# A change to a kernel

A Trainium2 kernel in raw Bass. Each change is traced through the code before it is run; then its result is given, and at the end why.

## The inputs

From the reference program:

~~~python
D_MODEL = 1024
BATCH = 1
SEQ = 512
DEPTH = 2
N_MIXERS = 2
HEAD_DIM = 64
V_DIM = 2 * HEAD_DIM
N_HEADS = D_MODEL // V_DIM
QK_WIDTH = N_HEADS * 2 * HEAD_DIM
V_WIDTH = N_HEADS * V_DIM
ROT_DIM = HEAD_DIM // 4
ROPE_THETA = 500000.0
Q_BLOCK = 128
CONV_WIDTH = 3
CONV_DIM = D_MODEL
D_FF = 4 * D_MODEL
EPS = 1e-6
N_ATTN = (DEPTH + 1) // 2
N_CONV = DEPTH // 2
N_A_LAYERS = DEPTH // 2
N_B_LAYERS = DEPTH - N_A_LAYERS
DN_ALPHA = (2 * DEPTH) ** 0.25
DN_BETA = (8 * DEPTH) ** -0.25
SSD_EXPAND = 2
SSD_D_INNER = SSD_EXPAND * D_MODEL
SSD_HEAD_DIM = 64
SSD_N_HEADS = SSD_D_INNER // SSD_HEAD_DIM
SSD_N_GROUPS = 8
SSD_HEADS_PER_GROUP = SSD_N_HEADS // SSD_N_GROUPS
SSD_D_STATE = 128
SSD_CONV = 4
SSD_CHUNK = 128
SSD_GN = SSD_N_GROUPS * SSD_D_STATE
SSD_CONV_DIM = SSD_D_INNER + 2 * SSD_GN
SSD_IN_DIM = 2 * SSD_D_INNER + 2 * SSD_GN + SSD_N_HEADS
SSD_DT_MIN = 0.001
SSD_DT_MAX = 0.1
MLA_N_HEADS = D_MODEL // 128
MLA_Q_RANK = 384
MLA_KV_RANK = 256
MLA_NOPE = 128
def setup_inputs(seed=0):
    out = dict(first_inputs(seed))
    for name, value in second_inputs(seed + 1).items():
        if name != "x":
            out[name + "_2"] = value
    return out
def setup_inputs(seed=0):
    import zlib
    import numpy as np
    out = dict(_drawn_inputs(seed))
    spreads = {}
    factors = {'attn_lambda_q2': 8.0,
     'norm_mlp_post': 3.092,
     'ssd_conv_b_2': 8.0,
     'ssd_D_2': 8.0,
     'ssd_norm_g_2': 8.0,
     'kv_norm_g_2': 8.0,
     'kv_up_k_2': 3.083,
     'q_down_proj_2': 2.676,
     'q_norm_g_2': 8.0,
     'q_up_proj_2': 2.731,
     'ffn_conv_b_2': 6.678}
    for name, (base, spread) in spreads.items():
        noise = np.random.default_rng([zlib.crc32(name.encode()), seed]).standard_normal(out[name].shape)
        drawn = base * np.exp(spread * noise) if base else spread * noise
        out[name] = __import__('jax').numpy.asarray(drawn.astype(out[name].dtype))
    for name, factor in factors.items():
        out[name] = (out[name] * factor).astype(out[name].dtype)
    return out
~~~

## The kernel

This version passes the check below. Parts that the changes do not touch are left out, as marked.

~~~python
import math
from contextlib import ExitStack, contextmanager
import numpy as np
import concourse.bass as bass
from concourse import mybir
F32 = mybir.dt.float32
F32R = mybir.dt.float32r
I32 = mybir.dt.int32
ACT = mybir.ActivationFunctionType
ALU = mybir.AluOpType
AX_X = mybir.AxisListType.X
P = 128
T = 512
TB = T // P
D = 1024
DT_ = D // P
HEADS = 8
NEG = -float(2 ** 100)
SEED = 8
# ... lines 20 to 26 left out
EPS = 1e-6
# ... lines 28 to 32 left out
SSD_H = 32
HPG = 4
PD = 64
# ... lines 36 to 44 left out
TRI_W = (512, 512, 256)
# ... lines 46 to 61 left out
class Stage:
    def __init__(self, name, iters, slabs, ring):
        self.name, self.iters, self.slabs, self.ring = name, iters, slabs, ring
        self.first = None
# ... lines 66 to 68 left out
    def end(self):
        return self.first + len(self.slabs) * self.iters
class Slab:
    def __init__(self, slot, k, width, source, use, freed):
        self.slot, self.k, self.width, self.source, self.use, self.freed = slot, k, width, source, use, freed
def loop(eng, n, start=0):
    return range(start, n)
SECTIONS = ("attention", "mlp 0", "conv", "mlp 1", "ssd", "ffn 0", "mla", "ffn 1")
def program(nc, a, out, sections=SECTIONS):
    ctx = ExitStack()
    V, NV = vector_columns()
    C, NC = constant_columns()
# ... lines 81 to 88 left out
    hh = sb("hh", [P, DT_, T], F32R)
    hl = sb("hl", [P, DT_, T], F32R)
# ... lines 91 to 97 left out
    tmp = sb("tmp", [P, 6, T])
# ... lines 99 to 102 left out
    ps = ctx.enter_context(nc.psum_tensor("ps", [P, 8, T], F32))
    ident, ones = con[:, C["ident"]:C["ident"] + P], con[:, C["ones"]:C["ones"] + P]
# ... lines 105 to 112 left out
    gather = cb[:, 2, :]
    r_two, r_four, r_sum = fac[:, 0:4], fac[:, 4:8], fac[:, 8:12]
    lam2 = sm[:, 61:63]
    def new(name):
        return ctx.enter_context(nc.semaphore(name))
    class s:
        landed = [new(f"landed{k}") for k in range(RING)]
        hi_done = new("hi_done")
# ... lines 121 to 126 stand in the diff
        bank_free = new("bank_free")
        const_in = new("const_in")
        x_in = new("x_in")
        const_r = new("const_r")
        stat_in = new("stat_in")
        stat_used = new("stat_used")
# ... lines 133 to 141 left out
        acc_done = new("acc_done")
        out_done = new("out_done")
        squared = new("squared")
        hid_hi = new("hid_hi")
        hid_lo = new("hid_lo")
        conv_read = new("conv_read")
# ... lines 148 to 188 left out
        ot_lo = new("ot_lo")
# ... lines 190 to 200 left out
        decay_done = new("decay_done")
# ... lines 202 to 204 left out
        w_lo = new("w_lo")
# ... lines 206 to 216 left out
        sc_conv = new("sc_conv")
# ... lines 218 to 230 left out
        z_silu = new("z_silu")
# ... lines 232 to 236 left out
        m_out_lo = new("m_out_lo")
# ... lines 238 to 341 left out
    for st in stream:
        st.first = len(slabs)
# ... lines 344 to 360 left out
    class Split:
        def __init__(self):
            self.hi_next = self.lo_next = 0
# ... lines 364 to 370 left out
        def lo(self, pool, end):
            while self.lo_next < min(end, len(slabs)):
                slab = slabs[self.lo_next]
                pool.wait_ge(s.hi_done, self.lo_next + 1)
                w = slice(0, slab.k * slab.width)
                pool.tensor_tensor(wl[:, slab.slot, w], stg[:, slab.slot, w], wh[:, slab.slot, w].bitcast(F32),
                                   ALU.subtract).then_inc(s.lo_done, 1)
                self.lo_next += 1
    split = Split()
    def lead(st):
        return LEAD - RING + st.ring
    def hi_after(act, st, pos, i):
        split.hi(act, st.at(pos, i) + 1 + lead(st))
    def lo_after(pool, st, pos, i):
        split.lo(pool, st.at(pos, i) + 1 + lead(st))
    def lo_stage(pool, st):
        split.lo(pool, st.end + lead(st))
    def wait_product(eng, st, pos, i):
        eng.wait_ge(s.multiplied, st.at(pos, i) + 1)
# ... lines 390 to 393 left out
    def multiply(pe, st, pos, i, po, xh, xl, x0, col0=0, m=P, first=True, last=True, signal=True, ready=None):
        slab = slabs[st.at(pos, i)]
        slot, k, width = slab.slot, slab.k, slab.width
        pe.wait_ge(s.lo_done, st.at(pos, i) + 1)
        for j in range(k):
            if ready:
                ready(j)
            c = j * width + col0
            end = product(pe, po, wh[:, slot, c:c + m], wl[:, slot, c:c + m], xh[:, x0 + j, :], xl[:, x0 + j, :],
# ... lines 403 to 409 stand in the diff
            h.ready(pe, j)
            for pos, po in parts:
                slot, width = slabs[st.at(pos, i)].slot, slabs[st.at(pos, i)].width
                w = slice(j * width, j * width + po.shape[0])
# ... lines 414 to 421 stand in the diff
        tallies[name] = tallies.get(name, 0) + n
        return tallies[name] - n
    class Dense:
        def __init__(self, st, xh, xl, parts, ready, kind, gather=None, from_parts=False):
            self.gather, self.from_parts = gather, from_parts
            self.st, self.xh, self.xl, self.parts, self.ready, self.kind = st, xh, xl, parts, ready, kind
            self.tiles = len(st.slabs) // parts
            self.ring = min(self.tiles, 4)
            self.bank = 4 if parts > 1 or self.tiles > 4 else 0
            self.before = acc_before[0]
            acc_before[0] += self.tiles * st.iters
            self.g0 = tally("gathered", DT_ + 1) if gather else 0
            self.sq0 = tally("acc_sq", DT_) if gather == "squares" else 0
        def tensor(self, pe):
            st = self.st
            for i in loop(pe, st.iters):
                for t in range(self.tiles):
                    pe.wait_ge(s.acc_done, self.tiles * i + (SEED + self.before + t - self.ring + 1))
                    x0 = 0
                    for q in range(self.parts):
                        pos = t * self.parts + q
                        multiply(pe, st, pos, i, ps[:, self.bank + t % self.ring, :], self.xh, self.xl, x0, first=q == 0,
                                 last=q == self.parts - 1,
                                 ready=(lambda j, x0=x0: self.ready(pe, x0 + j)) if t == 0 else None)
                        x0 += st.slabs[pos][0]
        def scalar(self, act):
            st = self.st
            for i in loop(act, st.iters):
                for t in range(self.tiles):
                    hi_after(act, st, (t + 1) * self.parts - 1, i)
                    if self.gather == "squares":
                        j = self.tiles * i + t
                        act.wait_ge(s.acc_done, j + (SEED + self.before + 1))
                        act.wait_ge(s.gathered, j + (SEED + self.g0))
                        act.activation(tmp[:, 4 + t % 2, :], tile(acc, j), ACT.Square).then_inc(s.acc_sq, 1)
        def vector(self, dve):
            st = self.st
            if self.gather:
                dve.memset(gather, 0.0).then_inc(s.gathered, 1)
            for i in loop(dve, st.iters):
                for t in range(self.tiles):
                    wait_product(dve, st, (t + 1) * self.parts - 1, i)
                    j = self.tiles * i + t
                    m, po = tile(acc, j), ps[:, self.bank + t % self.ring, :]
                    if self.kind == "copy":
                        dve.tensor_copy(m, po).then_inc(s.acc_done, 1)
                    elif self.kind == "add":
                        dve.tensor_tensor(m, m, po, ALU.add).then_inc(s.acc_done, 1)
                    elif self.from_parts:
                        dve.scalar_tensor_tensor(m, tile(hh, j).bitcast(F32), DN_ALPHA, po, ALU.mult,
                                                 ALU.add).then_inc(s.half_sum, 1)
                        dve.wait_ge(s.half_sum, j + 1)
                        dve.scalar_tensor_tensor(m, tile(hl, j).bitcast(F32), DN_ALPHA, m, ALU.mult,
                                                 ALU.add).then_inc(s.acc_done, 1)
                    else:
                        dve.scalar_tensor_tensor(m, tile(xT, j), DN_ALPHA, po, ALU.mult,
                                                 ALU.add).then_inc(s.acc_done, 1)
                    if self.gather:
                        if self.gather == "squares":
                            dve.wait_ge(s.acc_sq, j + (self.sq0 + 1))
                            src = tmp[:, 4 + t % 2, :]
                        else:
                            dve.wait_ge(s.acc_done, j + (SEED + self.before + 1))
                            src = m
                        dve.wait_ge(s.gathered, j + (SEED + self.g0 + 1))
# ... lines 487 to 493 stand in the diff
    tiles_before = [0]
    hidden_before = [0]
    class Up:
        def __init__(self, st, h, norm):
            self.norm = norm
            self.st, self.h, self.tiles = st, h, 4
            self.before = tiles_before[0]
            tiles_before[0] += self.tiles * st.iters
            self.hid = hidden_before[0]
            hidden_before[0] += self.tiles * st.iters
            self.sq = squares_before[0]
            squares_before[0] += self.tiles * st.iters
# ... lines 506 to 517 stand in the diff
                    wait_product(act, self.st, t, i)
                    act.wait_ge(s.squared, 4 * i + (SEED + self.sq + t - 1))
                    act.activation(tmp[:, t % 2, :], ps[:, t, :], ACT.Relu).then_inc(s.bank_free, 1)
                    hi_after(act, self.st, t, i)
# ... lines 522 to 530 stand in the diff
                                      ALU.mult).then_inc(s.squared, 1)
                    dve.wait_ge(s.hid_hi, 4 * i + (self.hid + t + 1))
                    dve.tensor_tensor(tile(bl, 4 * i + t), tmp[:, 2 + t % 2, :],
                                      tile(bh, 4 * i + t).bitcast(F32), ALU.subtract).then_inc(s.hid_lo, 1)
        def gpsimd(self, pool):
            lo_stage(pool, self.st)
# ... lines 537 to 539 left out
    class Reduction:
        count = 0
        stats = 0
        pows = 0
        def __init__(self, n, width, eps, bank, squares=True, gathered=None, factor=False):
            self.gathered, self.factor = gathered, factor
            self.n, self.scale, self.eps, self.bank, self.squares = n, 1.0 / width, eps, bank, squares
            self.r, self.s0, self.p = Reduction.count, Reduction.stats, Reduction.pows
            self.q0 = Reduction.sq
            Reduction.count += 1
            Reduction.stats += n
            Reduction.pows += squares
            Reduction.sq += n * (not gathered)
        sq = 0
        def square(self, act, j, src):
            act.wait_ge(s.stat_used, SEED + self.s0 + j - 1)
# ... lines 556 to 562 stand in the diff
                src = tmp[:, 4 + j % 2, :]
            for b in range(TB):
                end = pe.matmul(ps[:, 7, b:b + 1], src[:, b * P:(b + 1) * P], ones[:, 0:1],
                                start=j == 0 and b == 0, stop=j == self.n - 1, skip_group_check=True)
            end.then_inc(s.stat_used, 1)
        def tensor(self, pe):
            for j in range(self.n):
                self.stat(pe, j)
            self.spread(pe)
        def spread(self, pe):
            pe.wait_ge(s.diag_done, self.r + 1)
            pe.matmul(ps[:, self.bank, :], ones, diag[:], start=True, stop=True).then_inc(s.bc_done, 1)
        def vector(self, dve):
            dve.wait_ge(s.stat_used, SEED + self.s0 + self.n)
# ... lines 577 to 596 left out
            dve.tensor_tensor(diag[:].rearrange("p (b t) -> p b t", b=TB),
                              ident.rearrange("p (a t) -> p a t", a=1).to_broadcast([P, TB, P]),
                              r.rearrange("p (b a) -> p b a", a=1).to_broadcast([P, TB, P]),
                              ALU.mult).then_inc(s.diag_done, 1)
        def gpsimd(self, pool):
            if self.squares:
                pool.wait_ge(s.var_done, self.r + 1)
# ... lines 604 to 625 stand in the diff
            self.link(dve)
        def square_of(self, dve):
            dve.tensor_tensor(r_four, r_two, r_two, ALU.mult).then_inc(s.factor_done, 1)
# ... lines 629 to 647 stand in the diff
            self.h = tally("h", DT_)
        def ready(self, pe, k):
            pe.wait_ge(s.h_lo, self.h + k + 1)
    class PreNorm:
        def __init__(self, gain, layer, waits):
            self.gain, self.layer, self.waits = gain, layer, waits
            self.red = Reduction(DT_, D, EPS, 4)
            self.h, self.new = tally("h", DT_), tally("h_new", DT_)
        def scalar(self, act):
            for j in range(DT_):
                self.waits(act, j)
                self.red.square(act, j, xT[:, j, :])
            for j in range(DT_):
                act.wait_ge(s.h_new, self.new + j + 1)
                act.activation(hh[:, j, :], acc[:, j, :], ACT.Copy).then_inc(s.h_hi, 1)
        def tensor(self, pe):
            self.red.tensor(pe)
        def vector(self, dve):
            self.red.vector(dve)
            self.red.ready(dve)
            def low(j):
                dve.wait_ge(s.h_hi, self.h + j + 1)
                dve.tensor_tensor(hl[:, j, :], acc[:, j, :], hh[:, j, :].bitcast(F32),
                                  ALU.subtract).then_inc(s.h_lo, 1)
            for j in range(DT_):
                self.waits(dve, j)
                dve.scalar_tensor_tensor(acc[:, j, :], xT[:, j, :], v(self.gain, self.layer * DT_ + j),
                                         ps[:, 4, :], ALU.mult, ALU.mult).then_inc(s.h_new, 1)
                if j > 0:
                    low(j - 1)
            low(DT_ - 1)
        def gpsimd(self, pool):
            self.red.gpsimd(pool)
        def ready(self, pe, k):
            pe.wait_ge(s.h_lo, self.h + k + 1)
    class PostNorm:
        def __init__(self, gain, layer, dense, then=None, factor=None):
            self.gain, self.layer, self.dense = gain, layer, dense
            self.red = Reduction(1, D, EPS, 6, gathered=dense, factor=factor)
            self.then = then()
            self.n = tally("norm", DT_)
            self.x = tally("x", DT_)
        def scalar(self, act):
            if self.then:
                for j in range(DT_):
                    self.done(act, j)
                    g = v(self.then.gain, self.then.layer * DT_ + j) if self.then.gain else 1.0
                    act.activation(hh[:, j, :], xT[:, j, :], ACT.Copy, scale=g).then_inc(s.h_hi, 1)
                    if self.then.gain:
                        self.then.square(act, j, xT[:, j, :])
            split.hi(act, split.hi_next + (2 if self.then.gain else 1))
        def tensor(self, pe):
            self.red.tensor(pe)
        def vector(self, dve):
            self.red.vector(dve)
            self.red.ready(dve)
            def add(j):
                dve.wait_ge(s.normed, self.n + j + 1)
                dve.tensor_tensor(xT[:, j, :], xT[:, j, :], acc[:, j, :], ALU.add).then_inc(s.x_new, 1)
            def low(j):
                dve.wait_ge(s.h_hi, self.then.h + j + 1)
                if self.then.gain:
                    dve.scalar_tensor_tensor(hl[:, j, :], xT[:, j, :], v(self.then.gain, self.then.layer * DT_ + j),
                                             hh[:, j, :].bitcast(F32), ALU.mult, ALU.subtract).then_inc(s.h_lo, 1)
                else:
                    dve.tensor_tensor(hl[:, j, :], xT[:, j, :], hh[:, j, :].bitcast(F32),
                                      ALU.subtract).then_inc(s.h_lo, 1)
            for j in range(DT_ + 1):
                if j < DT_:
                    dve.scalar_tensor_tensor(acc[:, j, :], acc[:, j, :], v(self.gain, self.layer * DT_ + j),
                                             ps[:, 6, :], ALU.mult, ALU.mult).then_inc(s.normed, 1)
                if j > 0 and self.then:
                    low(j - 1)
                if j < DT_:
# ... lines 722 to 728 stand in the diff
    SCORED = {3: (1, 2), 2: (6, 6), 0: (6, 6), 1: (8, 8)}
    MAXED = {3: 1, 2: 3, 0: 3, 1: 4}
    SCORE = {(c, 3): (c, 0) for c in range(2)} | {(c, 2): (2 + c, 0) for c in range(2)}
    SCORE |= {(c, 0): (2 + c, 384) for c in range(2)} | {(c, 1): (4, 256 * c) for c in range(2)}
    POFF = {0: 0, 1: 128, 2: 384, 3: 768}
    def attended(eng_transpose, src, done):
        for kt in (0, 1, 3, 2):
            bank, off = TRI[kt]
            for b in range(kt, TB):
                end = eng_transpose(ps[:, bank, off + (b - kt) * P:off + (b - kt + 1) * P],
                                    src[:, POFF[b] + kt * P:POFF[b] + (kt + 1) * P], ident)
            if kt != 1:
                end.then_inc(done, 1)
    class DiffAttention:
        V_, Q_, K_, A_ = 8, 9, 10, 11
        cos, sin = cb[:, 0, :], cb[:, 1, :]
        prob = [acc[:, 2:5, :].rearrange("p a t -> p (a t)"), acc[:, 5:8, :].rearrange("p a t -> p (a t)")]
        def __init__(self, st, h):
            self.st, self.h = st, h
        def project(self, pe, h, c):
            multiply(pe, self.st, c, h, ps[:, 5 + c, :], hh, hl, 0)
        def scores(self, pe, h):
            pe.wait_ge(s.qk_lo, 2 * h + 2)
            for b in ORDER:
                for c in range(2):
                    bank, off = SCORE[c, b]
                    n, q0 = (b + 1) * P, b * P
# ... lines 756 to 760 left out
                    product(pe, ps[:, bank, off:off + n],
                            bh[rows, self.Q_, q0:q0 + P], bl[rows, self.Q_, q0:q0 + P],
# ... lines 763 to 768 left out
        def values(self, pe, h):
            pe.wait_ge(s.at_lo, 3 * h + 3)
            for b in range(TB):
                for kt in range(b + 1):
# ... lines 773 to 775 left out
                    end = product(pe, ps[:, 4, b * P:(b + 1) * P], bh[:, self.A_ + t, w], bl[:, self.A_ + t, w],
                                  bh[:, self.V_, k], bl[:, self.V_, k], kt == 0, kt == b)
            end.then_inc(s.pv_done, 1)
# ... lines 779 to 782 left out
        def turn_v(self, pe, h):
            pe.wait_ge(s.raw_done, 3 * h + 3)
            for b in range(TB):
                end = pe.transpose(ps[:, 7, b * P:(b + 1) * P], tmp[:, 2, b * P:(b + 1) * P], ident)
            end.then_inc(s.vt_done, 1)
        def out_transposed(self, pe, h, v_head):
            pe.wait_ge(s.v_lo, v_head + 1)
            pe.wait_ge(s.o_norm, h + 1)
            for b in range(TB):
                end = pe.transpose(ps[:, 7, b * P:(b + 1) * P], tmp[:, 5, b * P:(b + 1) * P], ident)
            end.then_inc(s.ot_done, 1)
        def tensor(self, pe):
# ... lines 795 to 797 left out
            def body(h, before):
# ... lines 799 to 805 left out
                if before:
                    pe.wait_ge(s.ot_lo, h + SEED)
# ... lines 808 to 819 left out
            pe.wait_ge(s.ot_lo, SEED + HEADS - 1)
# ... lines 821 to 905 left out
        def out_norm(self, dve, h):
            dve.wait_ge(s.o_sq, 4 * h + 4)
            dve.tensor_scalar(ovar, oss, 1.0 / P, EPS, ALU.mult, ALU.add).then_inc(s.o_var, 1)
# ... lines 909 to 929 left out
        def out_lo(self, dve, h):
            dve.wait_ge(s.ot_hi, h + 1)
            dve.scalar_tensor_tensor(tile(bl, h), ps[:, 7, :], subg, tile(bh, h).bitcast(F32),
                                     ALU.mult, ALU.subtract).then_inc(s.ot_lo, 1)
# ... lines 934 to 965 left out
        def ready(self, pe, k):
            pe.wait_ge(s.ot_lo, SEED + k + 1)
    class ShortConv:
        r, r_squared = cb[:, 0, :], cb[:, 1, :]
        def __init__(self, st, h):
            self.st, self.h = st, h
            self.hid = hidden_before[0]
            hidden_before[0] += DT_
        def tensor(self, pe):
            def tiles(i, u):
# ... lines 976 to 986 stand in the diff
        def scalar(self, act):
            for i in loop(act, 4):
                for u in range(2):
                    if i == 0 and u == 0:
                        self.h.red.ready(act)
                        act.activation(self.r, ps[:, 6, :], ACT.Copy).then_inc(s.conv_factor, 1)
                        act.activation(self.r_squared, ps[:, 6, :], ACT.Square).then_inc(s.conv_factor, 1)
# ... lines 994 to 1000 left out
        def vector(self, dve):
            self.h.red.vector(dve)
# ... lines 1003 to 1029 left out
    class LayerNorm:
        def __init__(self, gain, bias, layer, dense, last=False):
            self.gain, self.bias, self.layer, self.last = gain, bias, layer, last
            self.mean = Reduction(1, D, 0.0, 5, squares=False, gathered=dense)
            self.var = Reduction(DT_, D, LN_EPS, 6)
            self.cen, self.n, self.x = tally("centered", DT_), tally("norm", DT_), tally("ln_x", DT_)
            self.h = 0 if last else tally("h", DT_)
# ... lines 1037 to 1039 left out
        def scalar(self, act):
# ... lines 1041 to 1043 left out
            for j in range(DT_):
                act.wait_ge(s.normed, self.n + j + 1)
                b = v(self.bias, self.layer * DT_ + j)
                if not self.last:
                    act.activation(hh[:, j, :], acc[:, j, :], ACT.Identity, bias=b).then_inc(s.h_hi, 1)
                act.activation(xT[:, j, :], acc[:, j, :], ACT.Identity, bias=b).then_inc(s.ln_x, 1)
            split.hi(act, split.hi_next + RING - LEAD)
        def vector(self, dve):
            self.mean.vector(dve)
            self.mean.ready(dve)
            for j in range(DT_):
                dve.tensor_tensor(acc[:, j, :], acc[:, j, :], ps[:, 5, :], ALU.subtract).then_inc(s.centered, 1)
            self.var.vector(dve)
            self.var.ready(dve)
            def low(j):
                dve.wait_ge(s.h_hi, self.h + j + 1)
                dve.scalar_tensor_tensor(hl[:, j, :], acc[:, j, :], v(self.bias, self.layer * DT_ + j),
                                         hh[:, j, :].bitcast(F32), ALU.add, ALU.subtract).then_inc(s.h_lo, 1)
            for j in range(DT_):
                dve.scalar_tensor_tensor(acc[:, j, :], acc[:, j, :], v(self.gain, self.layer * DT_ + j),
                                         ps[:, 6, :], ALU.mult, ALU.mult).then_inc(s.normed, 1)
                if j > 0 and not self.last:
                    low(j - 1)
            if not self.last:
                low(DT_ - 1)
# ... lines 1069 to 1072 left out
        def done(self, eng, j):
            eng.wait_ge(s.ln_x, self.x + j + 1)
        def ready(self, pe, k):
            pe.wait_ge(s.h_lo, self.h + k + 1)
    class GatedUp:
        def __init__(self, st, layer, tile0, h):
            self.fresh = tile0 == 0
            self.st, self.w0, self.b0, self.h = st, layer * 3 * 2 * FFN_T + tile0, layer * 2 * FFN_T + tile0, h
            self.before = tally("ffn_bank", 4 * st.iters)
            self.n = tally("ffn_tiles", 2 * st.iters)
            self.hid = hidden_before[0]
            hidden_before[0] += 2 * st.iters
        def taps(self, n, tap, i, u):
            return v("ffn_w", 2 * i + (self.w0 + tap * 2 * FFN_T + n * FFN_T + u))
        def tensor(self, pe):
            if self.fresh:
                pe.wait_ge(s.conv_read, SEED + self.before)
                multiply_together(pe, self.st, [(t, ps[:, t, :]) for t in range(4)], 0, self.h)
            for i in loop(pe, self.st.iters, int(self.fresh)):
                for t in range(4):
                    pe.wait_ge(s.conv_read, 4 * i + (SEED + self.before + t - 3))
                    multiply(pe, self.st, t, i, ps[:, t, :], hh, hl, 0)
        def scalar(self, act):
            for i in loop(act, self.st.iters):
                for u in range(2):
# ... lines 1098 to 1104 left out
                    act.wait_ge(s.conv_read, 4 * i + (SEED + self.before + 2 * u + 1))
# ... lines 1106 to 1108 left out
        def vector(self, dve):
            for i in loop(dve, self.st.iters):
                for u in range(2):
                    for n in range(2):
                        x, y = ps[:, 2 * u + n, :], tmp[:, 3 * u + n, :]
                        dve.wait_ge(s.ffn_scaled, 4 * i + (2 * self.n + 2 * u + n + 1))
                        dve.scalar_tensor_tensor(y[:, 1:T], x[:, 0:T - 1], self.taps(n, 1, i, u), y[:, 1:T],
                                                 ALU.mult, ALU.add).then_inc(s.ffn_tap, 1)
                        dve.wait_ge(s.ffn_tap, 4 * i + (2 * self.n + 2 * u + n + 1))
                        dve.scalar_tensor_tensor(y[:, 2:T], x[:, 0:T - 2], self.taps(n, 0, i, u), y[:, 2:T],
                                                 ALU.mult, ALU.add).then_inc(s.conv_read, 1)
                    gate, value, th = (tmp[:, 3 * u + n, :] for n in range(3))
                    dve.wait_ge(s.ffn_gate, 2 * i + (self.n + u + 1))
                    dve.scalar_tensor_tensor(gate, th, 1.0, gate, ALU.add, ALU.mult).then_inc(s.ffn_silu, 1)
                    dve.wait_ge(s.ffn_silu, 2 * i + (self.n + u + 1))
                    dve.scalar_tensor_tensor(value, gate, 0.5, value, ALU.mult, ALU.mult).then_inc(s.ffn_hidden, 1)
                    dve.wait_ge(s.hid_hi, 2 * i + (self.hid + u + 1))
                    dve.tensor_tensor(tile(bl, 2 * i + u), value, tile(bh, 2 * i + u).bitcast(F32),
                                      ALU.subtract).then_inc(s.hid_lo, 1)
        def gpsimd(self, pool):
            lo_stage(pool, self.st)
    class Latents:
# ... lines 1131 to 1133 left out
        def __init__(self, st, h):
            self.st, self.h = st, h
            self.kv = Reduction(2, KV_RANK, EPS, 6)
            self.q = Reduction(3, Q_RANK, EPS, 6)
# ... lines 1138 to 1146 left out
        def scalar(self, act):
# ... lines 1148 to 1159 left out
            for n, (t, put) in enumerate(zip(self.TILES, self.PUT)):
                act.wait_ge(s.kvq_norm, n + 1)
                act.activation(hh[:, put, :], acc[:, t, :], ACT.Copy).then_inc(s.kvq_hi, 1)
            act.wait_ge(s.kr_done, 3)
            act.activation(hh[0:64, 5, :], acc[0:64, 2, :], ACT.Copy).then_inc(s.kvq_hi, 1)
# ... lines 1165 to 1215 left out
    class LatentAttention:
        QN, QR, KN, V_, A_ = 8, 9, 10, 11, 12
# ... lines 1218 to 1221 left out
        def __init__(self, st):
            self.st = st
# ... lines 1224 to 1226 left out
        def project_kv(self, pe, h):
# ... lines 1228 to 1231 left out
            for b in range(TB):
                tok = slice(b * P, (b + 1) * P)
                for j in range(k):
                    w = slice(j * width, (j + 1) * width)
                    end = product(pe, ps[:, 7, tok], hh[:, j, tok], hl[:, j, tok], wh[:, slot, w], wl[:, slot, w],
                                  j == 0, j == k - 1)
            end.then_inc(s.multiplied, 1)
# ... lines 1239 to 1252 left out
        def values(self, pe, h):
            pe.wait_ge(s.m_v_lo, h + 1)
            pe.wait_ge(s.m_out_lo, h + SEED)
            for kt in range(TB):
                t, off = TRI[kt]
                w, k = slice(off, off + (TB - kt) * P), slice(kt * P, (kt + 1) * P)
                end = product(pe, ps[:, 3, kt * P:T], bh[:, self.V_, k], bl[:, self.V_, k],
                              bh[:, self.A_ + t, w], bl[:, self.A_ + t, w], kt == 0, kt == TB - 1)
            end.then_inc(s.m_pv, 1)
# ... lines 1262 to 1354 left out
        def low(self, dve, h, n, t, src, rows=P):
            dve.wait_ge(s.m_hi, 3 * h + n + 1)
            dve.tensor_tensor(bl[0:rows, t, :], src, bh[0:rows, t, :].bitcast(F32), ALU.subtract).then_inc(s.m_lo, 1)
# ... lines 1358 to 1373 left out
        def out_lo(self, dve, h):
            dve.wait_ge(s.m_out_hi, h + 1)
            dve.tensor_tensor(tile(bl, h), ps[:, 3, :], tile(bh, h).bitcast(F32), ALU.subtract).then_inc(s.m_out_lo, 1)
# ... lines 1377 to 1401 left out
        def ready(self, pe, k):
            pe.wait_ge(s.m_out_lo, SEED + k + 1)
# ... lines 1404 to 1407 left out
    class StepSizes:
        def __init__(self, st, h):
            self.st, self.h = st, h
        def tensor(self, pe):
            multiply(pe, self.st, 0, 0, ps[0:SSD_H, 5, :], hh, hl, 0, m=SSD_H, ready=lambda j: self.h.ready(pe, j))
        def turn(self, pe):
            pe.wait_ge(s.cum_done, 4)
            for r in range(TB):
# ... lines 1416 to 1418 left out
                end = pe.transpose(ps[:, 5, P + r * SSD_H:P + (r + 1) * SSD_H], acc[0:SSD_H, 0, r * P:(r + 1) * P],
                                   ident[0:SSD_H, 0:SSD_H])
            end.then_inc(s.cum_t, 1)
# ... lines 1422 to 1453 left out
        def tables(self, dve):
            dve.wait_ge(s.cum_done, 4)
            for p in range(3):
                src = xT[0:SSD_H, p, 0:TRI_W[p]]
                dve.tensor_copy(CUM[p][0:SSD_H], src).then_inc(s.cum_n, 1)
# ... lines 1459 to 1467 left out
    class Ssd:
        B_, C_, X_, W_ = 8, 9, 10, 12
# ... lines 1470 to 1474 left out
        def __init__(self, st, half, steps, before):
            self.before = before
            self.st, self.g0, self.i0, self.steps = st, GROUPS // 2 * half, half, steps
        def project(self, pe, i, pos):
            j = i + self.g0
            if pos in (1, 2):
                pe.wait_ge(s.z_silu, 2 * j + (SEED + pos - 2))
            else:
                pe.wait_ge(s.sc_conv, 4 * j + (SEED + max(0, pos - 2)))
            multiply(pe, self.st, pos, i - self.i0, ps[:, pos % 3, :], hh, hl, 0)
        def cb_products(self, pe, i):
# ... lines 1486 to 1488 left out
            for r in (0, 1, 3, 2):
                row, off = TRI[r]
                k = slice(r * P, (r + 1) * P)
                end = product(pe, ps[:, 3 + row, off:off + T - r * P], bh[:, self.B_, k], bl[:, self.B_, k],
                              bh[:, self.C_, r * P:T], bl[:, self.C_, r * P:T], True, True)
                if r != 1:
                    end.then_inc(s.cb_done, 1)
        def decays(self, pe, i, k):
# ... lines 1497 to 1502 left out
            for r in (0, 1, 3, 2):
# ... lines 1504 to 1506 left out
                end = pe.matmul(ps[:, 3 + row, off:off + P], mask_r, ident_r, start=False, stop=True)
                if r != 1:
                    end.then_inc(s.decay_done, 1)
        def outputs(self, pe, i, k):
            j = i + self.g0
            pe.wait_ge(s.w_lo, 12 * j + (3 * k + 3 + SEED))
            pe.wait_ge(s.y_copied, 4 * j + (k + SEED))
            for r in range(TB):
# ... lines 1515 to 1518 left out
                end = product(pe, ps[0:PD, 6, r * P:T], bh[:, self.X_ + r // 2, x], bl[:, self.X_ + r // 2, x],
                              bh[:, self.W_ + row, w], bl[:, self.W_ + row, w], r == 0, r == TB - 1)
            end.then_inc(s.y_done, 1)
        def group_sums(self, pe, i, p):
            pe.wait_ge(s.y_sq, 2 * (i + self.g0) + p + 1)
            for b in range(TB):
                end = pe.matmul(ps[:, 7, b:b + 1], tmp[:, 5, b * P:(b + 1) * P], ones[:, 0:1],
                                start=p == 0 and b == 0, stop=p == 1, skip_group_check=True)
            end.then_inc(s.y_stat, 1)
        def group_spread(self, pe, i):
            pe.wait_ge(s.y_diag, i + self.g0 + 1)
            pe.matmul(ps[:, 7, :], ones, diag[:], start=True, stop=True).then_inc(s.y_bc, 1)
        def turn_x(self, pe, i):
            j = i + self.g0
            for c in range(TB):
                for p in range(2):
# ... lines 1535 to 1537 left out
                    end = pe.transpose(ps[:, 3 + c // 2, o:o + P], x[:, c * P:(c + 1) * P], ident)
                if c % 2:
                    end.then_inc(s.x_nat, 1)
# ... lines 1541 to 1588 left out
        def gate(self, act, i, n):
            j = i + self.g0
            act.wait_ge(s.sc_conv, 4 * j + (SEED + n + 1))
# ... lines 1592 to 1608 left out
        def head_exps(self, act, i, k):
            j = i + self.g0
            act.wait_ge(s.w_lo, 12 * j + (3 * k + SEED))
            for n, r in enumerate((0, 1, 3, 2)):
                row, off = TRI[r]
                act.wait_ge(s.decay_done, 12 * j + (SEED + 3 * k + (1, 2, 2, 3)[n]))
# ... lines 1615 to 1630 left out
        def y_square(self, act, i, p):
# ... lines 1632 to 1634 left out
            act.activation(tmp[:, 5, :], self.y[p], ACT.Square).then_inc(s.y_sq, 1)
# ... lines 1636 to 1683 left out
        def select(self, dve, i):
            j = i + self.g0
            dve.wait_ge(s.decay_done, 12 * j + SEED)
# ... lines 1687 to 1689 left out
        def weights(self, dve, i, k):
# ... lines 1691 to 1701 left out
            for p in range(3):
                dve.wait_ge(s.w_hi, 12 * j + 3 * k + p + 1)
                w = slice(0, TRI_W[p])
                dve.tensor_tensor(bl[:, self.W_ + p, w], self.decay[:, p, w], bh[:, self.W_ + p, w].bitcast(F32),
                                  ALU.subtract).then_inc(s.w_lo, 1)
        def taps(self, dve, i, n):
# ... lines 1708 to 1710 left out
            for d in (1, 2, 3):
                op = dve.scalar_tensor_tensor(y[:, d:T], x[:, 0:T - d], self.conv_col(i, n, 3 - d), y[:, d:T],
                                              ALU.mult, ALU.add)
                op.then_inc(s.sc_conv if d == 3 else s.sc_tap, 1)
# ... lines 1715 to 1725 left out
        def z_silus(self, dve, i, n):
            dve.wait_ge(s.z_gate, 2 * (i + self.g0) + n + 1)
            dve.scalar_tensor_tensor(self.zs[n], tmp[:, 2 + 2 * n, :], 1.0, ps[:, 1 + n, :],
                                     ALU.add, ALU.mult).then_inc(s.z_silu, 1)
# ... lines 1730 to 1839 left out
        def vector(self, dve):
            dve.memset(half4, -0.5).then_inc(s.lam_in, 1)
            dve.wait_ge(s.const_in, 10 * 16)
            dve.tensor_copy(ident_r, ident).then_inc(s.const_r, 1)
            dve.tensor_copy(cr[:, P:], acc[:, 0:2, :].rearrange("p a t -> p (a t)")[:, 0:P + HPG * P])\
                .then_inc(s.const_r, 1)
            for n in range(2):
                dve.tensor_tensor(tmp[:, 2 * n, 0:64], tmp[:, 2 * n, 0:64], tmp[:, 2 * n + 1, 0:64],
                                  ALU.mult).then_inc(s.lam_sum, 1)
                dve.wait_ge(s.lam_sum, 2 * n + 1)
                dve.reduce_sum(lam2[:, n:n + 1], tmp[:, 2 * n, 0:64], axis=AX_X).then_inc(s.lam_sum, 1)
            dve.tensor_scalar(vec[:, V["ssd_w"]:V["ssd_b"] + 32], vec[:, V["ssd_w"]:V["ssd_b"] + 32], 0.5, None,
                              ALU.mult).then_inc(s.lam_done, 1)
            dve.tensor_scalar(subg, v("subln"), 1.0 - LAMBDA_INIT, None, ALU.mult).then_inc(s.lam_done, 1)
            dve.wait_ge(s.lam_exp, 1)
            dve.scalar_tensor_tensor(lam, lam2[:, 1:2], -LAMBDA_INIT, lam2[:, 0:1],
                                     ALU.add, ALU.subtract).then_inc(s.lam_done, 1)
            dve.wait_ge(s.lam_done, 3)
# ... lines 1858 to 1867 left out
    def x_loaded(eng, j):
        eng.wait_ge(s.x_in, 32)
    class Finish:
        def __init__(self, waits):
            self.waits = waits
# ... lines 1873 to 1882 left out
    for n, section in enumerate(sections):
# ... lines 1884 to 1903 left out
        elif section.startswith("mlp"):
            layer = int(section[-1])
            norm = h
            for half in range(2):
                up, down = st_mlp[layer, half]
                hid = hidden_before[0]
                add(Up(up, h, norm=half == 0))
                kind = ("copy",) if half == 0 else ("add", "squares")
                d = add(Dense(down, bh, bl, 2, hidden_ready(hid), *kind))
            post = add(PostNorm("mlp_post", layer, d, next_input, factor=norm))
            x, h = post.done, post.then
# ... lines 1915 to 1938 left out
    steps.append(Finish(x))
    with nc.Block() as block:
        @block.sync
        def _(sp):
            steps[0].sync(sp)
            load_slabs(sp)
# ... lines 1945 to 1951 stand in the diff
                step.gpsimd(pool)
        @block.scalar
        def _(act):
            for step in steps[:-1]:
                step.scalar(act)
        @block.vector
# ... lines 1958 to 1969 left out
def packed_vectors(x):
    at, n = vector_columns()
    rows = np.zeros((n, P), np.float32)
    def put(name, arr):
        arr = np.ascontiguousarray(arr).reshape(-1)
        k = -(-arr.size // P)
        rows[at[name]:at[name] + k].reshape(-1)[:arr.size] = arr
    put("mix_pre", x["norm_mixer_pre"])
    put("mix_post", x["norm_mixer_post"])
    put("mlp_pre", x["norm_mlp_pre"])
    put("mlp_post", x["norm_mlp_post"])
    put("conv_w", x["conv_w"])
    put("subln", x["attn_subln_g"])
    put("ssd_w", x["ssd_conv_w_2"])
    put("ssd_b", x["ssd_conv_b_2"])
    put("ssd_norm", x["ssd_norm_g_2"])
    put("ssd_D", np.repeat(x["ssd_D_2"], PD))
    put("A_log", np.tile(x["ssd_A_log_2"].reshape(-1), 2))
    put("dt_bias", np.tile(x["ssd_dt_bias_2"].reshape(-1), 2))
# ... lines 1989 to 2052 left out
~~~

## The check

Each version is built for the chip and then run in the instruction-level simulator with its race detector on. The run must end, and the outputs must be finite and agree with the reference within bounds. A version can fail by a data race, a semaphore race, a deadlock, NaN or inf, wrong values, a read of memory that it has not written, or a refusal by the build. The simulator fills memory that was never written with NaN and refuses most reads of bytes that still belong to an earlier tile.

## Change 1, to the kernel above

~~~diff
--- before.py
+++ after.py
@@ -121,6 +121,8 @@
         lo_done = new("lo_done")
         multiplied = new("multiplied")
         gathered = new("gathered")
+        sq_put = new("sq_put")
+        sq_added = new("sq_added")
         acc_sq = new("acc_sq")
         half_sum = new("half_sum")
         factor_done = new("factor_done")
@@ -403,7 +405,7 @@
                           first and j == 0, last and j == k - 1)
         if signal:
             end.then_inc(s.multiplied, 1)
-    def multiply_together(pe, st, parts, i, h, after=None):
+    def multiply_together(pe, st, parts, i, h):
         for pos, _ in parts:
             pe.wait_ge(s.lo_done, st.at(pos, i) + 1)
         for j in range(DT_):
@@ -414,8 +416,6 @@
                 end = product(pe, po, wh[:, slot, w], wl[:, slot, w], hh[:, j, :], hl[:, j, :], j == 0, j == DT_ - 1)
                 if j == DT_ - 1:
                     end.then_inc(s.multiplied, 1)
-            if after:
-                after(pe, j)
     acc_before = [0]
     tallies = {}
     def tally(name, n):
@@ -487,7 +487,7 @@
                         dve.tensor_tensor(gather, gather, src, ALU.add).then_inc(s.gathered, 1)
         def gpsimd(self, pool):
             lo_stage(pool, self.st)
-        def all_gathered(self, eng):
+        def all_added(self, eng):
             eng.wait_ge(s.gathered, SEED + self.g0 + DT_ + 1)
         def done(self, eng, j):
             eng.wait_ge(s.acc_done, SEED + self.before + j + 1)
@@ -506,12 +506,13 @@
         def tensor(self, pe):
             if self.norm:
                 pe.wait_ge(s.bank_free, SEED + self.before)
-                multiply_together(pe, self.st, [(t, ps[:, t, :]) for t in range(4)], 0, self.h,
-                                  after=self.h.after)
+                multiply_together(pe, self.st, [(t, ps[:, t, :]) for t in range(4)], 0, self.h)
             for i in loop(pe, self.st.iters, int(self.norm)):
                 for t in range(4):
                     pe.wait_ge(s.bank_free, 4 * i + (SEED + self.before + t - 3))
                     multiply(pe, self.st, t, i, ps[:, t, :], hh, hl, 0)
+                    if self.norm and i == 1 and t == 0:
+                        self.h.stat(pe)
         def scalar(self, act):
             for i in loop(act, self.st.iters):
                 for t in range(4):
@@ -522,9 +523,9 @@
                     act.wait_ge(s.squared, 4 * i + (SEED + self.sq + t + 1))
                     act.activation(tile(bh, 4 * i + t), tmp[:, 2 + t % 2, :], ACT.Copy).then_inc(s.hid_hi, 1)
         def vector(self, dve):
-            if self.norm:
-                self.h.vector(dve)
             for i in loop(dve, self.st.iters):
+                if self.norm and i == 2:
+                    self.h.vector(dve)
                 for t in range(4):
                     dve.wait_ge(s.bank_free, 4 * i + (SEED + self.before + t + 1))
                     dve.tensor_tensor(tmp[:, 2 + t % 2, :], tmp[:, t % 2, :], tmp[:, t % 2, :],
@@ -556,7 +557,7 @@
             act.activation(tmp[:, 4 + j % 2, :], src, ACT.Square).then_inc(s.stat_in, 1)
         def stat(self, pe, j):
             if self.gathered:
-                self.gathered.all_gathered(pe)
+                self.gathered.all_added(pe)
                 src = gather
             else:
                 pe.wait_ge(s.stat_in, self.q0 + j + 1)
@@ -604,22 +605,44 @@
                 pool.tensor_tensor(rstd4, stat4, half4, ALU.pow).then_inc(s.rstd_done, 1)
         def ready(self, eng):
             eng.wait_ge(s.bc_done, self.r + 1)
+    class Summed:
+        def __init__(self):
+            self.p0 = tally("sq_put", DT_)
+            self.a0 = tally("sq_added", DT_ - 1)
+        def square(self, act, j, src):
+            if j > 3:
+                act.wait_ge(s.sq_added, SEED + self.a0 + j - 3)
+            act.activation(self.put(j), src, ACT.Square).then_inc(s.sq_put, 1)
+        def put(self, j):
+            return gather if j == 0 else tmp[:, 3 + j % 3, :]
+        def add_up(self, pool):
+            for j in range(1, DT_):
+                pool.wait_ge(s.sq_put, self.p0 + j + 1)
+                if j > 1:
+                    pool.wait_ge(s.sq_added, SEED + self.a0 + j - 1)
+                pool.tensor_tensor(gather, gather, self.put(j), ALU.add).then_inc(s.sq_added, 1)
+        def all_added(self, eng):
+            eng.wait_ge(s.sq_added, SEED + self.a0 + DT_ - 1)
     class Deferred:
         def __init__(self, gain, layer):
             self.gain, self.layer = gain, layer
-            self.s0, self.q0 = Reduction.stats, Reduction.sq
-            Reduction.stats += DT_
-            Reduction.sq += DT_
+            self.s0 = Reduction.stats
+            Reduction.stats += 1
             self.h, self.f = tally("h", DT_), tally("factor", 5)
-            self.n = DT_
-            self.gathered = None
             self.links = 0
-        square, stat = Reduction.square, Reduction.stat
+            self.summed = Summed()
+            self.square = self.summed.square
+        def stat(self, pe):
+            self.summed.all_added(pe)
+            for b in range(TB):
+                end = pe.matmul(ps[:, 7, b:b + 1], gather[:, b * P:(b + 1) * P], ones[:, 0:1],
+                                start=b == 0, stop=True, skip_group_check=True)
+            end.then_inc(s.stat_used, 1)
         def link(self, dve):
             self.links += 1
             dve.wait_ge(s.factor_done, self.f + self.links)
         def vector(self, dve):
-            dve.wait_ge(s.stat_used, SEED + self.s0 + DT_)
+            dve.wait_ge(s.stat_used, SEED + self.s0 + 1)
             dve.tensor_scalar(r_two, ps[:, 7, 0:4], 1.0 / D, EPS, ALU.mult, ALU.add).then_inc(s.factor_done, 1)
             self.link(dve)
             dve.reciprocal(r_two, r_two).then_inc(s.factor_done, 1)
@@ -629,19 +652,15 @@
             self.link(dve)
         def ready(self, pe, k):
             pe.wait_ge(s.h_lo, self.h + k + 1)
-        def after(self, pe, j):
-            self.stat(pe, j)
     class DeferredSpread:
         def __init__(self, gain, layer):
             self.gain, self.layer = gain, layer
-            self.red = Reduction(DT_, D, EPS, 6)
+            self.summed = Summed()
+            self.red = Reduction(1, D, EPS, 6, gathered=self.summed)
+            self.square = self.summed.square
             self.h = tally("h", DT_)
-        def square(self, act, j, src):
-            self.red.square(act, j, src)
         def ready(self, pe, k):
             pe.wait_ge(s.h_lo, self.h + k + 1)
-        def after(self, pe, j):
-            self.red.stat(pe, j)
     class Plain:
         gain = None
         def __init__(self):
@@ -722,7 +741,10 @@
                     add(j)
         def gpsimd(self, pool):
             self.red.gpsimd(pool)
-            split.lo(pool, split.lo_next + (2 if self.then.gain else 1))
+            if self.then.gain:
+                split.lo(pool, split.lo_next + 1)
+                self.then.summed.add_up(pool)
+            split.lo(pool, split.lo_next + 1)
         def done(self, eng, j):
             eng.wait_ge(s.x_new, self.x + j + 1)
     ORDER = (3, 2, 0, 1)
@@ -976,11 +998,12 @@
                 for n, read in enumerate((s.c_copied, s.conv_u, s.gated)):
                     pe.wait_ge(read, 2 * i + (SEED + u - 1))
                     multiply(pe, self.st, 3 * u + n, i, ps[:, 3 * u + n, :], hh, hl, 0)
-            multiply_together(pe, self.st, [(n, ps[:, n, :]) for n in range(3)], 0, self.h, after=self.h.after)
+            multiply_together(pe, self.st, [(n, ps[:, n, :]) for n in range(3)], 0, self.h)
             multiply(pe, self.st, 3, 0, ps[:, 3, :], hh, hl, 0)
+            self.h.red.stat(pe, 0)
+            multiply(pe, self.st, 4, 0, ps[:, 4, :], hh, hl, 0)
             self.h.red.spread(pe)
-            for n in (1, 2):
-                multiply(pe, self.st, 3 + n, 0, ps[:, 3 + n, :], hh, hl, 0)
+            multiply(pe, self.st, 5, 0, ps[:, 5, :], hh, hl, 0)
             for i in loop(pe, 4, 1):
                 tiles(i, 0)
                 tiles(i, 1)
@@ -1945,7 +1968,7 @@
             steps[-1].sync(sp)
         @block.gpsimd
         def _(pool):
-            for sem in (s.gathered, s.bank_free, s.conv_read, s.acc_done, s.stat_used, s.squared, s.ot_lo, s.m_out_lo, s.sc_conv, s.z_silu, s.w_lo, s.decay_done,
+            for sem in (s.gathered, s.sq_added, s.bank_free, s.conv_read, s.acc_done, s.stat_used, s.squared, s.ot_lo, s.m_out_lo, s.sc_conv, s.z_silu, s.w_lo, s.decay_done,
                         s.y_copied, s.y_lo, s.y_stat, s.c_copied, s.conv_u, s.gated):
                 pool.sem_inc(sem, SEED)
             for step in steps[:-1]:
~~~

### Trace

**Step 1. Hunks in order.**
- Semaphores `sq_put` and `sq_added` are created.
- `multiply_together` loses `after` and its per-`j` call.
- `Dense.all_gathered` becomes `all_added`, still waiting on `s.gathered`.
- `Up.tensor` calls `self.h.stat(pe)` after tile t=0 of i=1. It reads `gather` and writes `ps[:, 7, 0:4]`.
- `Up.vector` runs `self.h.vector(dve)` at i=2 instead of at the start.
- `Reduction.stat` uses the new name.
- `Summed` is added: ACT squares into `gather` (j=0) or `tmp[:, 3 + j % 3, :]`; Pool adds into `gather`. It touches `sq_put` and `sq_added`.
- `Deferred` uses one `stat_used` tick instead of eight. `DeferredSpread` uses `Reduction(1, ..., gathered=self.summed)`.
- `PostNorm.gpsimd`: one `split.lo`, then `add_up`, then one more `split.lo`.
- `ShortConv.tensor`: `stat` moves after tile 3, `spread` after tile 4.
- `s.sq_added` joins the SEED list.

**Step 2. New semaphore counts.** The base a0 grows by 7 per `Summed`, and `add_up` gives 7 increments (j=1..7). For the first instance a0=0 and the start value is 8. Add j=1 makes 9 and add j=7 makes 15. `all_added` waits for 8+0+8-1=15, which matches. Add j=2 waits 9 and add j=7 waits 14. `sq_put` reaches 8, and add j waits p0+j+1; add j=1 waits 2, so both `gather` and `tmp[:, 4]` are written. The counts hold.

**Step 3. Slot reuse among the squares.** `put` gives j=1→4, 2→5, 3→3, 4→4, 5→5, 6→3, 7→4. Square 4 overwrites `tmp[:, 4]`, read by add 1; its wait is SEED+a0+1=9, which is add 1 done. Square 7 waits 12, which is add 4 done. Each reuse is covered by `act.wait_ge(s.sq_added, SEED + self.a0 + j - 3)`.

**Step 4. Is `gather` free when square 0 writes it?** PostNorm's PE read of `gather` ends with `stat_used`. From there `diag_done`, `bc_done`, `normed` and `x_new` follow in a chain, and ACT waits on `self.done(act, j)` before square 0. That closes the question.

**Step 5. Does anything hold ACT and Pool in a ring?** ACT's order in `PostNorm.scalar` is: for each j, wait `x_new`, write `hh`, call `self.then.square`. Only after all eight comes `split.hi(act, split.hi_next + (2 if self.then.gain else 1))`. That line did not change.

Pool's order in the new `PostNorm.gpsimd` is `self.red.gpsimd(pool)`, then `split.lo(pool, split.lo_next + 1)`, then `add_up`, then another `split.lo`. Inside `lo`, each slab first does `pool.wait_ge(s.hi_done, self.lo_next + 1)`.

So who has produced `hi_done` for the slab at `lo_next` when PostNorm begins? The step before it is the `Dense`. Its ACT side calls `hi_after(act, st, (t + 1) * self.parts - 1, i)`, which is `split.hi(act, st.at(pos, i) + 1 + lead(st))`. On the last trip t=tiles-1, pos is the last slab position and i the last iteration, so the bound is `st.end + lead(st)`. Its Pool side calls `lo_stage`, which is `split.lo(pool, st.end + lead(st))`. Both cursors therefore stop at the same number; call it N. Slabs 0..N-1 have their high parts issued, and `hi_done` can reach N and no more.

**Step 6. Following the ring with numbers.** In the first PostNorm whose `then` has a gain:
- Pool's first `split.lo` treats slab N and waits `hi_done >= N+1`.
- That increment comes from ACT's `split.hi` after the square loop.
- ACT passes squares 0 to 3, since `if j > 3` skips their wait. At j=4 it writes `hh[:, 4, :]`, then waits `sq_added >= SEED+a0+1`, which is 9 for a0=0.
- Only `add_up` at j=1 on Pool gives that value, and it stands behind the `hi_done` wait in Pool's own queue.

ACT waits for Pool and Pool waits for ACT. Both queues are strict FIFO by the Trainium skill's PSUM page, so neither can step past its wait. Before the change ACT's `square` waited only on `stat_used` from PE, which does not depend on this `split.lo` on Pool, so the same `split.lo` order could finish.

**Step 7. Can the cursors differ?** The body of `Split.hi`, `Stage.at` and the attention step's own calls are left out. For the ring to open, `hi_next` would have to exceed `st.end + lead(st)` before the Dense ends. Printed PostNorm extensions are one or two slabs on both sides equally, and a whole Dense stage lies after them. The `while` bounds in the Dense are absolute and equal for ACT and Pool. The clamp `min(end, len(slabs))` matters only at the last slabs, and a gained norm has its next Up or conv stage still ahead. No printed line gives ACT a lead.

**Step 8. Who else suffers.** DVE's `low(4)` can still run from `h_hi`, but `low(5)` waits for `hh[:, 5, :]`, which ACT never writes. PE stops in `multiply_together` at its lo or `h_lo` wait. Nothing downstream releases either party.

**Step 9. Remaining places.**
- `Up.vector` writes `tmp[:, 3, :]` at t=1, while add 6 on Pool reads it. Ordering there rests on a slab's `lo_done` coming after `add_up`; it depends on LEAD and RING, which are left out, so it stays open.
- `stat` at i=1 writes bank 7 while Up uses banks 0 to 3, so the banks are disjoint.
- `Deferred.vector` waits `SEED + self.s0 + 1`, matching one tick.
- Pool's operands are all SBUF, none in PSUM.
- In `ShortConv`, `spread` waits `diag_done`, which DVE supplies through `self.h.red.vector(dve)` after `stat`.

**Step 10. Weighing.** The possible race on `tmp[:, 3]` lies in the Up step, past the point where ACT stops. The ring of step 6 is independent of timing and is met at the first gained PostNorm. The forecast is a hang: ACT held at square 4 on `sq_added`, Pool held on `hi_done`.

Verdict before the run: it deadlocks (chance of passing: 7 in 100).

### Result

The version deadlocked.

~~~text
DeadlockException: Deadlock detected!
simulate(): machine quiescent with 63 timeline(s) still parked — deadlock:
  core 0 I-1085: parked on SemWait { wait: SyncWait { sync_type: semaphore, id: 106, ant_name: Some("hi_done"), wait_mode: sem_ge_imm, wait_value: Some(37), wait_reg: None }, receive_overhead_ns: 35 }
  core 0 I-11385: parked on SemWait { wait: SyncWait { sync_type: semaphore, id: 129, ant_name: Some("h_lo"), wait_mode: sem_ge_imm, wait_value: Some(14), wait_reg: None }, receive_overhead_ns: 29 }
~~~

## Trying a fix

Step 6 found it. `hi_done` at 37 is Pool's wait for slab 36, N in that step; `h_lo` at 14 is PE's for k=5, the `low(5)` of step 8. Moving `add_up` first breaks the ring; DVE's `all_added` wait settles step 9's open `tmp[:, 3, :]` overlap.

~~~diff
--- before.py
+++ after.py
@@ -525,4 +525,6 @@
         def vector(self, dve):
             for i in loop(dve, self.st.iters):
+                if self.norm and i == 0:
+                    self.h.summed.all_added(dve)
                 if self.norm and i == 2:
                     self.h.vector(dve)
@@ -743,6 +745,6 @@
             self.red.gpsimd(pool)
             if self.then.gain:
+                self.then.summed.add_up(pool)
                 split.lo(pool, split.lo_next + 1)
-                self.then.summed.add_up(pool)
             split.lo(pool, split.lo_next + 1)
         def done(self, eng, j):
~~~

Pool's adds now need only ACT's squares, and ACT's waits at squares 4 to 7 need only those adds, so ACT reaches `split.hi` and Pool's two slabs follow. The DVE wait needs only work queued before the Up step, so it adds no ring. `ShortConv` is already ordered by `stat_used` and `bc_done`. No count changes. A race in left-out lines over `gather` or `tmp`, hidden by the deadlock, is the remaining risk. Chance of passing: 85 in 100.

The patched version passed the check.

The run confirms that the ring is gone and the version passes; the patched version was not run on a chip. Putting `add_up` first cures the hang and gives up no overlap: ACT issues the high part of slab N only after its eight squares, so Pool's `split.lo` could not have run beside them. The DVE wait was not tested alone: it holds DVE's part of all of Up's first tiles for seven adds, though the first to need add 6 is t=1. In the failing run PE stood at `h_lo`, past the `lo_done` waits that open `multiply_together`, while Pool had not begun `add_up`, so in that Up step `lo_done` does not order the pair on `tmp[:, 3, :]`. Whether a left-out line, such as the body of `Split.hi`, orders it is not shown.

## Why change 1 failed

The rule comes from the code plus the Trainium skill's PSUM page: two in-order queues deadlock when each has a wait for the other ahead of the increment that the other's wait needs. In the original kernel Pool's `split.lo` had the same place, but ACT's squares waited on `stat_used` from PE, not on Pool. A chip would hang too (not run): the skill's page on debugging hangs names unsatisfiable semaphore waits as a cause.

The trace in hindsight. The forecast was right. Steps 5 and 6 decided it, and they hold. Steps 5 and 7 rested partly on left-out lines, the body of `Split.hi` and the attention step's calls; the deadlock fits them. Step 8 left PE at "its lo or `h_lo` wait"; the message shows the latter. The excerpt does not print ACT's `sq_added` wait. Step 9's doubt about `tmp[:, 3, :]` was never reached in the failing run. The patched version orders that pair by a wait of its own, so its pass does not say whether the overlap was a race before.

To carry over. When a change makes ACT wait on work newly added to Pool, list what Pool waits for ahead of that work, and check that none of it needs what ACT issues after its own new wait.
